# A change to a kernel

A Trainium2 kernel in Tile. Each change is traced through the code before it is run; then its result is given, and at the end why.

## The inputs

From the reference program:

~~~python
D_MODEL = 1024
BATCH = 1
SEQ = 1024
DEPTH = 1
GRID_W = 64
CTX_LEN = 256
N_MOD = 6
FNET_GROUPS = 8
FNET_GROUP_DIM = 64
FNET_WIDTH = FNET_GROUPS * FNET_GROUP_DIM
RET_HEADS = 8
RET_DK = 64
RET_DV = 64
RET_QK_WIDTH = RET_HEADS * RET_DK
RET_V_WIDTH = RET_HEADS * RET_DV
RET_CHUNK = 128
RET_DECAY_BASE = 5.0
IN_WIDTH = FNET_WIDTH + 2 * RET_QK_WIDTH + 2 * RET_V_WIDTH
IN_SPLITS = (FNET_WIDTH, FNET_WIDTH + RET_QK_WIDTH, FNET_WIDTH + 2 * RET_QK_WIDTH,
             FNET_WIDTH + 2 * RET_QK_WIDTH + RET_V_WIDTH)
MIX_WIDTH = FNET_WIDTH + RET_V_WIDTH
ROPE_BASE = 10000.0
N_EXPERTS = 32
TOP_K = 4
D_EXPERT = D_MODEL
SWIGLU_LIMIT = 7.0
SWIGLU_ALPHA = 1.702
MOE_BLOCK = 128
NORM_EPS = 1e-6
kernel_name = "hybrid_fnet_retention_moe_dit"
_first_inputs = setup_inputs
_narrow_inputs = setup_inputs
~~~

The reference program's inputs, by name, type and shape:

~~~text
x: float32 [1, 1024, 1024]
c: float32 [1, 1024]
ctx: float32 [1, 256, 1024]
c_ctx: float32 [1024]
mod_w: float32 [1, 1024, 6144]
mod_b: float32 [1, 6144]
norm_w: float32 [1, 2, 1024]
w_in: float32 [1, 1024, 2560]
w_out: float32 [1, 1024, 1024]
ret_decay: float32 [1, 2, 8]
ret_norm_w: float32 [1, 512]
router_w: float32 [1, 1024, 32]
router_b: float32 [1, 32]
expert_w1: float32 [1, 32, 1024, 2048]
expert_b1: float32 [1, 32, 2048]
expert_w2: float32 [1, 32, 1024, 1024]
expert_b2: float32 [1, 32, 1024]
final_norm_w: float32 [1024]
~~~

## The kernel

This version passes the check below. Parts that the changes do not touch are left out, as marked.

~~~python
from collections import defaultdict, deque
from contextlib import ExitStack
import numpy as np
import concourse.bass as bass
import concourse.tile as tile
from concourse import mybir
F32 = mybir.dt.float32
F32R = mybir.dt.float32r
BF = mybir.dt.bfloat16
F16 = mybir.dt.float16
I32 = mybir.dt.int32
U32 = mybir.dt.uint32
AF = mybir.ActivationFunctionType
OP = mybir.AluOpType
AX = mybir.AxisListType
PS = bass.MemoryType.PSUM
EPS = 1e-6
D = 1024
NT = 8
NCT = 2
NE = 32
# ... lines 22 to 52 left out
    z = np.zeros((64, 64))
    cc, sc = np.cos(a) / 256, np.sin(a) / 256
    c["chan"] = np.stack([np.block([[cc, z], [z, cc]]), np.block([[sc, z], [z, sc]])], axis=1)
    pos = np.arange(1024)
    row, col = (pos // 64).astype(np.float32), (pos % 64).astype(np.float32)
    fr = np.float32(10000.0) ** (-np.arange(16, dtype=np.float32) / np.float32(16))
    ang = np.concatenate([row[:, None] * fr, col[:, None] * fr], axis=1).astype(np.float32).astype(np.float64)
    cs = np.stack([np.cos(ang), np.sin(ang)], axis=1)
    c["rope"] = cs.reshape(8, 128, 2, 32).transpose(1, 0, 2, 3)
    i = np.arange(128)
    d = (i[None, :] - i[:, None]).astype(np.float64)
    misc = np.zeros((128, 5, 128))
    misc[:, 0] = np.eye(128)
    misc[:, 1] = np.maximum(d, 0)
    misc[:, 2] = np.maximum(-d, 0)
    misc[:, 3] = d > 0
    misc[:, 4] = (i[:, None] // 32) == (i[None, :] // 32)
    c["misc"] = misc
    cols = np.zeros((128, 8))
    cols[:, 0] = i + 1
    cols[:, 1] = 128 - i
    cols[:, 2] = 127 - i
    cols[:, 3] = i
    cols[:, 4] = 128
    cols[:, 5] = i % 32
    cols[:, 6] = 1024 + i
    cols[:, 7] = i
    caps = np.asarray(CAPS)[i % 32]
    cols = np.concatenate([cols, caps[:, None], i[:, None] + 1024, i[:, None] + 1152], axis=1)
    c["cols"] = cols
    c["caps"] = np.tile(np.asarray(CAPS)[None], (128, 1))
    c["rows"] = np.tile(np.concatenate([np.arange(32), 1 + np.arange(CMAX), np.tile(ORDER, 4)])[None], (128, 1))
    return {k: np.ascontiguousarray(v, dtype=np.float32) for k, v in c.items()}
class K:
    def __init__(self, nc, tc, T, dump=None, upto=None):
        self.nc, self.tc, self.T = nc, tc, T
        self.dump, self.upto = dump, upto
    def dumpt(self, name, t):
        if self.dump is not None and name in self.dump:
            self.nc.sync.dma_start(self.dump[name], t)
    def rstd(self, out, ss, n):
        nc = self.nc
        nc.vector.tensor_scalar(out, ss, 1.0 / n, EPS, op0=OP.mult, op1=OP.add)
        nc.gpsimd.tensor_tensor(out, out, self.mhalf[:, 0:out.shape[1]], op=OP.pow)
    def rms(self, sm, src, scratch):
        nc = self.nc
        ss = sm.tile([128, 3], F32, name="ss")
        for hf in range(2):
            nc.scalar.activation(scratch[hf], src[hf], AF.Square, accum_out=ss[:, hf:hf + 1])
        nc.vector.tensor_add(ss[:, 0:1], ss[:, 0:1], ss[:, 1:2])
        self.rstd(ss[:, 2:3], ss[:, 0:1], D)
        return ss[:, 2:3]
    def build(self):
        nc, tc, T = self.nc, self.tc, self.T
        with ExitStack() as es:
            const = es.enter_context(tc.tile_pool(name="const", bufs=1))
            self.const = const
            sc = const.tile([128, 8, 2], F32, name="sc")
            nc.sync.dma_start(sc[:, :, 0], T["c"].rearrange("a (p k) -> (a p) k", k=8))
            nc.sync.dma_start(sc[:, :, 1], T["c_ctx"].rearrange("(p k) -> p k", k=8))
            self.sc = sc
            misc = const.tile([128, 5, 128], F32, name="misc")
            nc.scalar.dma_start(misc, T["misc"])
            cols = const.tile([128, 11], F32, name="cols")
            nc.scalar.dma_start(cols, T["cols"])
            self.misc, self.cols = misc, cols
            rows = const.tile([128, NE + CMAX + 128], F32, name="rows")
            nc.scalar.dma_start(rows, T["rows"])
            self.iota, self.places, self.order = rows[:, 0:NE], rows[:, NE:NE + CMAX], rows[:, NE + CMAX:]
            self.mhalf = const.tile([128, 8], F32, name="mhalf")
            nc.vector.memset(self.mhalf, -0.5)
            self.ident = misc[:, 0, :]
            self.m5c = const.tile([128, 8], F32, name="m5c")
            self.m5s = const.tile([128, 8], F32, name="m5s")
            self.M = const.tile([128, NT, NE], BF, name="M")
            self.G = const.tile([128, NT, NE], F32, name="G")
            self.Mc = const.tile([128, NT + 1, NE], BF, name="Mc")
            self.onb = const.tile([128, 128], BF, name="onb")
            self.tri = const.tile([128, 128], BF, name="tri")
            dram = es.enter_context(tc.tile_pool(name="dram", bufs=1, space=bass.MemoryType.DRAM))
# ... lines 133 to 140 stand in the diff
            self.moe()
    def mixer(self):
        nc, tc, T = self.nc, self.tc, self.T
        ident, cols, misc = self.ident, self.cols, self.misc
        with ExitStack() as es:
            p1 = es.enter_context(tc.tile_pool(name="p1", bufs=1))
            up = es.enter_context(tc.tile_pool(name="up", bufs=1))
            sm = es.enter_context(tc.tile_pool(name="sm", bufs=2))
            pm = es.enter_context(tc.tile_pool(name="pm", bufs=4, space=PS))
            pt = es.enter_context(tc.tile_pool(name="pt", bufs=2, space=PS))
            po = es.enter_context(tc.tile_pool(name="po", bufs=2, space=PS))
            with tc.manual_schedule():
                self.mixing(p1, up, sm, pm, pt, po)
    def mixing(self, p1, up, sm, pm, pt, po):
        nc, T = self.nc, self.T
        ident, cols, misc = self.ident, self.cols, self.misc
        def unit(dt=F32):
            return up.tile([128, 512], dt, name="u", bufs=NU)
        def half():
            return up.tile([128, 512], BF, name="h", bufs=NH)
        def pair():
            return [unit(), unit()]
        def bank(pool=pm, name="mm"):
            return pool.tile([128, 512], F32, name=name)
        def bcast(ap, off, n):
            return bass.AP(tensor=ap.tensor, offset=ap.offset + off, ap=[[0, 128], [1, n]])
        def h3(ap):
            return ap.rearrange("p (h d) -> p h d", h=8)
        def a4(ap):
            return ap.rearrange("p (a n) -> p a n", a=4)
        def wide(col, n):
            return col.unsqueeze(2).to_broadcast([128, col.shape[1], n])
        def parts(x):
            hi, lo = unit(F32R), half()
            nc.scalar.activation(hi, x, AF.Copy)
            nc.vector.tensor_sub(lo, x, hi)
            return hi, lo
        def top(ap):
            return ap.bitcast(BF)[:, 1::2]
        slots, fill = defaultdict(list), deque()
        self.tick, self.credit, self.rate = 0, 0.0, 0.0
        def at(n, f):
            slots[self.tick + n].append(f)
        def waiting():
            ready = [q for q in fill if q[2] <= self.npass] or [q for q in fill if q[2] == 99]
            return ready[0] if ready else None
        def step():
            self.tick += 1
            for f in slots.pop(self.tick, []):
                f()
            self.credit += self.rate
            while True:
                q = waiting()
                if q is None or q[0] > self.credit:
                    break
                fill.remove(q)
                self.credit -= q[0]
                q[1]()
            self.credit = min(self.credit, 0.8)
        def flush():
            while slots:
                for f in slots.pop(min(slots)):
                    f()
        def product(ps, lhs, rhs, late=0):
            n = len(lhs)
            todo = []
            for ks in (range(n - late), range(n - late, n)):
                todo += [(lhs[k][0], rhs[k][0]) for k in ks]
                todo += [(lhs[k][1], top(rhs[k][0])) for k in ks]
                todo += [(top(lhs[k][0]), rhs[k][1]) for k in ks]
            for i, (l, r) in enumerate(todo):
                nc.tensor.matmul(ps, l, r, start=i == 0, stop=i == 3 * n - 1)
                if i % 4 == 3:
                    step()
        loads = []
        self.npass = self.nload = self.nraw = 0
        def begin(w, n, rate, ahead=None):
            self.npass, self.rate = n, rate
            allow(n)
            if ahead:
# ... lines 221 to 228 left out
        def stream(src, use, gate=99):
# ... lines 230 to 249 left out
        def weights(src, gate, scale=None, order=range(8)):
            got = []
            for k in order:
                def use(raw, s=None if scale is None or k < 4 else scale[:, k - 4:k - 3]):
                    p = []
                    def upper():
                        p.append(unit(F32R))
                        if s is None:
                            nc.scalar.activation(p[0], raw, AF.Copy)
                        else:
                            nc.scalar.activation(p[0], raw, AF.Copy, scale=s)
                    def lower():
                        hi, lo = p[0], half()
                        if s is None:
# ... lines 264 to 278 left out
        for name, r0, n in (("mod_b", 0, 48), ("norm_w", 48, 16), ("ret_norm_w", 64, 4)):
            nc.scalar.dma_start(rows[r0:r0 + n, :], bass.AP(tensor=T[name].tensor, offset=T[name].offset, ap=[[128, n], [1, 128]]))
# ... lines 281 to 290 left out
        sel = p1.tile([4, 2], F32, name="sel")
        nc.vector.tensor_add(sel, ident[0:4, 0:2], ident[0:4, 2:4])
        ps = bank(pt, "tr")
        nc.tensor.transpose(ps[:, 0:68], rows, ident[0:68, 0:68])
# ... lines 295 to 307 left out
        def place(t, k):
            if t < NT:
                g = 0 if t in SETS[0] else 1
                i = SETS[g].index(t)
                if xT[k][g] is None:
                    xT[k][g] = unit()
                return xT[k][g][:, i * 128:i * 128 + 128]
            if cT[k // 2] is None:
# ... lines 316 to 340 left out
        def turned(t, g):
            ps = src[t, g] = a4(bank(pt, "tr"))
            for k in range(4):
                nc.tensor.transpose(ps[:, k, :], src[t][g][:, k * 128:(k + 1) * 128], ident)
        def placed(t, g, moded):
            ps = src[t, g]
            v = 0 if t < NT else 1
            for k in range(4):
# ... lines 349 to 355 left out
                else:
                    nc.scalar.activation(dst, ps[:, k, :], AF.Copy)
# ... lines 358 to 362 left out
        def mprod(i):
# ... lines 364 to 382 left out
            def turn():
                for q in range(4):
                    nc.tensor.matmul(mcol[:, 4 * j + q, :], p["r"][0:4, q * 128:q * 128 + 128], sel, start=j == 0 and q == 0, stop=True, skip_group_check=True)
# ... lines 386 to 421 left out
        rest = plan[fetched:]
# ... lines 423 to 434 left out
        for x in rest:
# ... lines 436 to 471 left out
        def roped(ps, t, dst):
            p4 = ps.rearrange("p (h a d) -> p h a d", h=8, a=2)
            d4 = dst.rearrange("p (h a d) -> p h a d", h=8, a=2)
            cb = rope[:, t, 0:1, :].to_broadcast([128, 8, 32])
            sb = rope[:, t, 1:2, :].to_broadcast([128, 8, 32])
# ... lines 477 to 483 left out
        def turn4(x, evac):
            ps = bank(pt, "tr")
            for a in range(4):
                nc.tensor.transpose(ps[:, a * 128:(a + 1) * 128], x[:, a * 128:(a + 1) * 128], ident)
# ... lines 488 to 497 left out
        msk = p1.tile([128, 16], I32, name="msk")
# ... lines 499 to 534 left out
        def double(p):
            nc.vector.tensor_tensor(dec[p], dec[p], ident[:, None, :].to_broadcast([128, 4, 128]), op=OP.add)
# ... lines 537 to 541 left out
        def query(t):
# ... lines 543 to 546 left out
            def piece():
                turn4(qr, lambda ps: nc.scalar.activation(qT[t], a4(ps), AF.Copy, scale=0.125))
# ... lines 549 to 593 left out
        def after(t, kk):
            kT, pr = None, [None, None]
            def turn():
                nonlocal kT
                kT = a4(unit())
                turn4(kk, lambda ps: nc.scalar.activation(kT, a4(ps), AF.Copy))
            def sums():
# ... lines 601 to 609 left out
                if t == NT:
                    st[NT + 1] = states()
                    for dr, dst in ((0, st[NT + 1][:, :, 0, :]), (1, st[NT][:, :, 1, :])):
                        for sl, blk in kvp[dr]:
                            nc.scalar.activation(dst[sl], blk, AF.Copy)
# ... lines 615 to 622 left out
                for sl, blk in kvp[1]:
                    nc.scalar.activation(st[t][sl, :, 1, :], blk, AF.Copy)
# ... lines 625 to 637 left out
            def inner():
# ... lines 639 to 643 left out
                nc.scalar.activation(oc[t], o, AF.Copy)
# ... lines 645 to 650 left out
        for t in order:
# ... lines 652 to 655 left out
            else:
                nc.scalar.activation(kk, ps, AF.Copy)
# ... lines 658 to 661 left out
        def scan(t):
# ... lines 663 to 669 left out
            nc.scalar.activation(S[:, :, 1, :], runb[t], AF.Copy)
# ... lines 671 to 712 left out
        def ended():
            while loads or fill:
                q = waiting()
                if q is None or q[2] != 99:
# ... lines 717 to 722 left out
        def spread(c, hf):
            d = diag[c, hf] = unit()
            for q in range(4):
                nc.vector.tensor_scalar(d[:, q * 128:(q + 1) * 128], ident, modc[:, c, 4 * hf + q:4 * hf + q + 1], None, op0=OP.mult)
# ... lines 727 to 732 left out
        def biases():
            ps = [bank(pt, "tr").rearrange("p (j e) -> p j e", e=NE) for _ in range(2)]
            for j in range(24):
# ... lines 736 to 740 left out
                nc.tensor.transpose(ps[j // 16][:, j % 16, :], u, ident[0:NE, 0:NE])
            for q in range(2):
# ... lines 743 to 745 left out
                nc.scalar.activation(dj[:, 0:8, :], ps[0][:, 0:8, es], AF.Copy, scale=ALPHA)
                nc.vector.tensor_scalar(dj[:, 8:16, :], ps[0][:, 8:16, es], 1.0, None, op0=OP.add)
                nc.vector.scalar_tensor_tensor(dj[:, 16:24, :], ps[1][:, 0:8, es], ALPHA, self.m5c.unsqueeze(2).to_broadcast([128, 8, 16]), op0=OP.mult, op1=OP.mult)
# ... lines 749 to 760 left out
        for t in (0, 4, 1, 5, 2, 6, 3, 7):
            ps = proj(wf, t)
            if t < 4:
                zlo[t] = unit()
                nc.scalar.activation(zlo[t], ps, AF.Copy)
            else:
                for par, op in ((0, OP.add), (1, OP.subtract)):
                    u = unit()
                    nc.vector.tensor_tensor(u, zlo[t - 4], ps, op=op)
                    eo[t - 4, par] = parts(u)
# ... lines 771 to 774 left out
        for (c, hf), d in diag.items():
# ... lines 776 to 778 left out
            nc.scalar.activation(modr[c][hf], ps, AF.Copy)
# ... lines 780 to 782 left out
        def channels(ct, U, V):
# ... lines 784 to 788 left out
            nc.scalar.activation(b, pb, AF.Copy)
            f0, f1 = fr[ct] = pair()
            for par in range(2):
                sl = slice(par * 256, par * 256 + 256)
                nc.vector.tensor_sub(f0[:, par::2], pa[:, sl], b[:, sl])
# ... lines 794 to 796 left out
        for ct in range(4):
            cs = slice(ct * 128, (ct + 1) * 128)
            U, V = unit(), unit()
            for par in range(2):
                ps = bank()
                product(ps, [(eo[k, par][0][:, cs], eo[k, par][1][:, cs]) for k in range(4)], dft[4 * par:4 * par + 4])
                nc.scalar.activation(U[:, par * 256:par * 256 + 256], ps[:, 0:256], AF.Copy)
                nc.vector.tensor_copy(V[:, par * 256:par * 256 + 256], ps[:, 256:512])
# ... lines 805 to 822 left out
        def norm2(t, x):
# ... lines 824 to 830 left out
            def turn(g):
                def evac(ps):
                    xT[g] = a4(unit())
                    nc.scalar.activation(xT[g], a4(ps), AF.Copy)
# ... lines 835 to 871 left out
    def top4(self, t, lps, rs, rb, sm):
# ... lines 873 to 882 left out
        nc.vector.tensor_tensor(oh, self.iota[:, None, :].to_broadcast([128, 4, NE]), i8f.unsqueeze(2).to_broadcast([128, 4, NE]), op=OP.is_equal)
# ... lines 884 to 893 left out
        nc.vector.tensor_mul(oh, oh, e4.unsqueeze(2).to_broadcast([128, 4, NE]))
        nc.vector.tensor_reduce(self.G[:, t, :], oh.rearrange("p k e -> p e k"), axis=AX.X, op=OP.add)
    def routing(self, rp):
        nc, T = self.nc, self.T
        const, misc, cols, ident = self.late, self.misc, self.cols, self.ident
        self.prk = const.tile([128, NT, NE], F32, name="prk")
        self.grk = const.tile([128, NT, NE], F32, name="grk")
        self.aux = const.tile([128, NT, NE, 6], BF, name="aux")
        self.eid = const.tile([1, NE], I32, name="eid")
        self.nblk = const.tile([1, 1], I32, name="nblk")
        spare = self.wp.tile([128, 512], F32, name="raw", bufs=NRAW)
        capr = rp.tile([128, NE], F32, name="capr")
        nc.gpsimd.dma_start(capr, T["caps"])
        for t in range(NT):
            nc.gpsimd.memset(self.aux[:, t, :, 0], 128.0 * t)
        nc.gpsimd.memset(self.aux[:, :, :, 2], 1.0)
        nc.gpsimd.tensor_copy(self.aux[:, :, :, 1], cols[:, 7:8].unsqueeze(2).to_broadcast([128, NT, NE]))
        onb, tri = self.onb, self.tri
        mc4 = rp.tile([128, 4, NE], BF, name="mc4")
        nc.vector.tensor_copy(mc4, self.Mc[:, NT:NT + 1, :].to_broadcast([128, 4, NE]))
        pq = self.ph.tile([128, 2, 512], F32, name="ph")
        cnt, cntc = pq[:, 0, :], pq[:, 1, :]
        nc.tensor.matmul(cnt[:, 0:NE], onb, self.Mc[:, NT, :], start=True, stop=True)
        nc.tensor.matmul(cntc[:, 0:1], mc4.rearrange("p a e -> p (a e)"), onb[:, 0:1], start=True, stop=True)
        pr = self.ph.tile([128, 2, 512], F32, name="ph")
        pos = pr[:, 0, :]
        nc.tensor.matmul(pos[:, 0:256], tri, self.M.rearrange("p t e -> p (t e)"), start=True, stop=False)
        nc.tensor.matmul(pos[:, 0:256], onb, self.Mc[:, 0:NT, :].rearrange("p t e -> p (t e)"), start=False, stop=True)
        key = rp.tile([128, NE], F32, name="key")
        nc.vector.scalar_tensor_tensor(key, cnt[:, 0:NE], 32.0, self.iota, op0=OP.mult, op1=OP.subtract)
        keyc = rp.tile([128, 3], F32, name="keyc")
        nc.vector.scalar_tensor_tensor(keyc[:, 0:1], cntc[:, 0:1], 32.0, cols[:, 5:6], op0=OP.mult, op1=OP.subtract)
        scr = rp.tile([128, NE], F32, name="scr")
        nc.vector.tensor_scalar(scr, key, keyc[:, 0:1], None, op0=OP.is_gt, op1=OP.add, accum_out=keyc[:, 1:2])
        R = rp.tile([128, 128], F32, name="R")
        nc.vector.scalar_tensor_tensor(R, self.order, keyc[:, 1:2], misc[:, 4, :], op0=OP.is_equal, op1=OP.mult)
        er = pr[:, 1, :]
        nc.tensor.matmul(er[0:1, 0:NE], cols[0:NE, 5:6], R[0:NE, 0:NE], start=True, stop=True)
        nc.vector.tensor_copy(self.eid, er[0:1, 0:NE])
        pm = rp.tile([128, NT, NE], F32, name="pm")
        nc.vector.scalar_tensor_tensor(pm.rearrange("p t e -> p (t e)"), pos[:, 0:256], 1.0, self.M.rearrange("p t e -> p (t e)"), op0=OP.add, op1=OP.mult)
        def ranked(src, sT, put):
            ps = self.ph.tile([128, 2, 512], F32, name="ph")
            for g in range(2):
                nc.tensor.transpose(ps[:, 0, g * 128:(g + 1) * 128], src[:, 4 * g:4 * g + 4, :].rearrange("p t e -> p (t e)"), ident)
            nc.scalar.activation(sT, ps[:, 0, 0:256], AF.Copy)
            for g in range(2):
                nc.tensor.matmul(ps[:, 1, g * 128:(g + 1) * 128], sT[:, g * 128:(g + 1) * 128], R, start=g == 0, stop=True, skip_group_check=True)
            put(ps[:, 1, 0:256].rearrange("p (t e) -> p t e", t=NT))
        ranked(pm, spare[:, 0:256], lambda ps: nc.vector.tensor_copy(self.prk, ps))
        yield
        ranked(self.G, spare[:, 256:512], lambda ps: nc.vector.tensor_scalar(self.grk, ps, 1.0 / ALPHA, None, op0=OP.mult))
        self.parts3(self.aux[:, :, :, 3:6], self.grk, rp)
        cc = rp.tile([128, 1], F32, name="cc")
        nc.vector.tensor_copy(cc, cntc[:, 0:1])
        yield
        nb = rp.tile([NE, 4], F32, name="nb")
        er2 = self.px.tile([128, 4, 128], F32, name="px")
        nc.tensor.matmul(er2[0:NE, 0, 0:1], R[0:NE, 0:NE], cc[0:NE, :], start=True, stop=True)
        ecol = rp.tile([NE, 128], F32, name="ecol")
        nc.vector.tensor_copy(ecol, cols[0:NE, 5:6].to_broadcast([NE, 128]))
        eib = self.px.tile([128, 4, 128], F32, name="px")
        nc.tensor.matmul(eib[:, 0, 0:NE], ecol, R[0:NE, 0:NE], start=True, stop=True)
        nc.vector.tensor_sub(nb[:, 0:1], er2[0:NE, 0, 0:1], cols[0:NE, 8:9])
        ebr = rp.tile([128, NE], F32, name="ebr")
        nc.vector.tensor_copy(ebr, eib[:, 0, 0:NE])
        t128 = rp.tile([NE, 8], F32, name="t128")
        nc.vector.tensor_scalar(t128, self.places[0:NE, 0:8], 128.0, -128.0, op0=OP.mult, op1=OP.add)
        nc.vector.tensor_scalar(t128, t128, nb[:, 0:1], None, op0=OP.is_lt, op1=OP.add, accum_out=nb[:, 1:2])
        tri32 = rp.tile([NE, NE], F32, name="tri32")
        nc.vector.tensor_add(tri32, misc[0:NE, 3, 0:NE], ident[0:NE, 0:NE])
        nbw = rp.tile([NE, 128], F32, name="nbw")
        nc.vector.tensor_copy(nbw, nb[:, 1:2].to_broadcast([NE, 128]))
        yield
        cum = self.px.tile([128, 4, 128], F32, name="px")
        nc.tensor.matmul(cum[:, 0, 0:NE], nbw, tri32, start=True, stop=True)
        cumi = rp.tile([128, NE + 1], F32, name="cumi")
        nc.vector.memset(cumi[:, 0:1], 0.0)
        nc.vector.tensor_copy(cumi[:, 1:], cum[:, 0, 0:NE])
        nc.vector.tensor_copy(self.nblk, cumi[0:1, NE:NE + 1])
        tb = rp.tile([128, 4], F32, name="tb")
        nc.vector.tensor_scalar(scr, cumi[:, 1:], cols[:, 7:8], None, op0=OP.is_le, op1=OP.add, accum_out=tb[:, 0:1])
        ohr = rp.tile([128, NE], F32, name="ohr")
        nc.vector.tensor_scalar(ohr, self.iota, tb[:, 0:1], None, op0=OP.is_equal)
        bs = rp.tile([128, NE], F32, name="bs")
        nc.vector.tensor_scalar(bs, cumi[:, 0:NE], cols[:, 7:8], -128.0, op0=OP.subtract, op1=OP.mult)
        nc.vector.tensor_add(bs, bs, capr)
        nc.vector.tensor_mul(bs, bs, ohr)
        nc.vector.tensor_reduce(tb[:, 1:2], bs, axis=AX.X, op=OP.add)
# ... lines 983 to 992 stand in the diff
        r1 = pool.tile(list(src.shape), F32, name="r1")
        nc.vector.tensor_copy(dst[..., 0], src)
        nc.vector.tensor_sub(r1, src, dst[..., 0])
        nc.vector.tensor_copy(dst[..., 1], r1)
        nc.vector.tensor_sub(dst[..., 2], r1, dst[..., 1])
    def moe(self):
        nc, tc, T = self.nc, self.tc, self.T
        with ExitStack() as es:
            self.late = es.enter_context(tc.tile_pool(name="late", bufs=1))
            self.wp = es.enter_context(tc.tile_pool(name="wp", bufs=1))
            self.ep = es.enter_context(tc.tile_pool(name="ep", bufs=2))
            self.es_ = es.enter_context(tc.tile_pool(name="esm", bufs=2))
            self.px = es.enter_context(tc.tile_pool(name="px", bufs=2, space=PS))
            self.ph = es.enter_context(tc.tile_pool(name="ph", bufs=3, space=PS))
            rp = es.enter_context(tc.tile_pool(name="rp", bufs=1))
            fin = self.late.tile([128, D], F32, name="fin")
            with tc.manual_schedule():
                self.experts(self.routing(rp))
                nc.scalar.dma_start(fin, bass.AP(tensor=T["final_norm_w"].tensor, offset=T["final_norm_w"].offset, ap=[[0, 128], [1, D]]))
            self.overflow()
            sums = []
            for t in range(NT // 2):
                sums.append(self.wp.tile([128, 2, D], F32, name="raw", bufs=NRAW))
                for i in range(2):
                    nc.sync.dma_start(sums[t][:, i, :], self.acc[(2 * t + i) * 128:(2 * t + i + 1) * 128, :])
            for t in range(NT):
                a = sums[t // 2][:, t % 2, :]
                sq = self.ep.tile([128, D], F32, name="orow", bufs=2)
                ss = self.es_.tile([128, 3], F32, name="ss")
                nc.scalar.activation(sq, a, AF.Square, accum_out=ss[:, 0:1])
                self.rstd(ss[:, 1:2], ss[:, 0:1], D)
                nc.vector.scalar_tensor_tensor(a, a, ss[:, 1:2], fin, op0=OP.mult, op1=OP.mult)
                nc.sync.dma_start(T["out"][0, t * 128:(t + 1) * 128, :], a)
    def experts(self, routing):
        nc, T = self.nc, self.T
        STEPS = [(q, s) for q in range(4) for s in range(2)] + [(4, 0), (5, 0), (4, 1), (5, 1)]
        U = [(r, q, s) for r in range(NE) for q, s in STEPS]
        raw, low, info, B, X, A, Y, pss = {}, {}, {}, {}, {}, {}, {}, {}
        reg = {}
        self.loaded = 0
        freed = set()
        def load(u):
            r, q, s = U[u]
            if u % 12 == 0:
                reg[r] = nc.sync.value_load(self.eid[0:1, r:r + 1], min_val=0, max_val=NE - 1)
                B[r] = self.es_.tile([128, 24], F32, name="bias", bufs=3)
            raw[u] = self.block(reg[r], q, s)
            if u % 12 == 0:
                nc.sync.dma_start(B[r], self.biasd[:, bass.ds(reg[r], 1), :].rearrange("p a j -> p (a j)"))
        def loads(spare=0):
            while self.loaded < len(U) and (self.loaded < NRAW - spare or self.loaded - NRAW in freed):
                load(self.loaded)
                self.loaded += 1
        def lower(u):
            if u < len(U):
# ... lines 1048 to 1058 stand in the diff
            ip = self.px.tile([128, 2, 2, 8], F32, name="px")
            if inf is None:
                inf = self.es_.tile([128, 2, 2, 8], F32, name="inf", bufs=3)
            k = len(rs)
            first = True
            for b in range((w + 127) // 128):
                m = min(128, w - 128 * b)
                for i, r in enumerate(rs):
                    for t in range(NT):
                        nc.tensor.matmul(ip[0:m, i, b, lo:hi], sels[i][:, t, b * 128:b * 128 + m], self.aux[:, t, r, lo:hi], start=first, stop=t == NT - 1, skip_group_check=True)
                        first = False
            if not lo:
                idx = self.es_.tile([128, 2, 2], I32, name="idx", bufs=3)
            for b in range((w + 127) // 128):
                m = min(128, w - 128 * b)
                f = inf[0:m, 0:k, b, :]
                nc.vector.tensor_copy(f[:, :, lo:hi], ip[0:m, 0:k, b, lo:hi])
                if not lo:
                    nc.vector.tensor_scalar(f[:, :, 6], f[:, :, 2], 1.0, self.cols[0:m, 9 + b:10 + b], op0=OP.subtract, op1=OP.mult)
                    nc.vector.tensor_sub(f[:, :, 6], f[:, :, 0], f[:, :, 6])
                    nc.vector.tensor_add(idx[0:m, 0:k, b], f[:, :, 6], f[:, :, 1])
                if hi > 3:
                    nc.vector.tensor_add(f[:, :, 7], f[:, :, 3], f[:, :, 4])
                    nc.vector.tensor_add(f[:, :, 7], f[:, :, 7], f[:, :, 5])
            if not lo:
                for i, r in enumerate(rs):
                    info[r] = [(min(128, CAPS[r] - b * 128), idx[:, i, b:b + 1], inf[:, i, b, 7:8]) for b in range((CAPS[r] + 127) // 128)]
            return inf
        rows = {}
        def gather(r):
            for b, (m, idx, gate) in enumerate(info[r]):
                rows[r, b] = self.ep.tile([128, D], F32, name="rows")
                nc.gpsimd.indirect_dma_start(out=rows[r, b][0:m, :], out_offset=None, in_=self.Hd, in_offset=bass.IndirectOffsetOnAxis(ap=idx[0:m, :], axis=0))
        def turn(r):
            if r >= NE:
                return []
            n = CAPS[r]
            X[r] = self.ep.tile([128, 8, 3, n], F16, name="xT", bufs=2)
            out = []
            for b, (m, _, _) in enumerate(info[r]):
                parted = [(0, 4), (4, 8)] if m > 64 else [(0, 8)]
                out += [lambda b=b, m=m, ks=ks: self.turn(rows[r, b], X[r], ks, b, m) for ks in parted]
            return out
        def run(q):
            while q:
                q.pop(0)()
        def finish(r):
            if r < 0:
                return []
            out = {}
            def step(b, m, idx, gate, h):
                if h == 0:
                    out[b] = self.ep.tile([128, D], F32, name="orow", bufs=2)
                ps = self.px.tile([128, 4, 128], F32, name="px")
                for k in range(4):
                    nc.tensor.transpose(ps[0:m, k, :], Y[r][:, 4 * h + k, b * 128:b * 128 + m], self.ident)
                def rest():
                    nc.scalar.activation(out[b][0:m, h * 512:(h + 1) * 512], ps[0:m].rearrange("p a n -> p (a n)"), AF.Copy, scale=gate[0:m, :])
                    if h:
                        nc.gpsimd.indirect_dma_start(out=self.acc, out_offset=bass.IndirectOffsetOnAxis(ap=idx[0:m, :], axis=0), in_=out[b][0:m, :], in_offset=None, compute_op=OP.add)
                return rest
            return [lambda b=b, m=m, idx=idx, gate=gate, h=h: step(b, m, idx, gate, h) for b, (m, idx, gate) in enumerate(info[r]) for h in range(2)]
        sels = {}
# ... lines 1122 to 1135 stand in the diff
        gather(1)
        for u in range(1, AHEAD):
            lower(u)
        for r in (2, 3):
            sels[r] = select(r)
        pend, side, rest = [], [], []
        for u, (r, q, s) in enumerate(U):
            n, t = CAPS[r], u % 12
            bias = lambda j, r=r: B[r][:, j:j + 1]
            if t == 0:
                A[r] = self.ep.tile([128, 8, 3, n], F16, name="act", bufs=1)
                side = finish(r - 1)
            if t == 7:
                side = turn(r + 1)
            if t == 8:
                Y[r] = self.ep.tile([128, 8, n], F32, name="yT", bufs=1)
            if not s:
                pss[r, q] = self.ph.tile([128, 2, 512], F32, name="ph")
            ps = pss[r, q]
# ... lines 1155 to 1160 stand in the diff
            if t == 8:
# ... lines 1162 to 1177 stand in the diff
                if r + 2 < NE:
                    gather(r + 2)
        run(rest)
        for stages in pend:
            run(stages)
        for st in finish(NE - 1):
            st()()
    def block(self, e, q, s):
        src = self.T["expert_w1" if q < 4 else "expert_w2"][0][bass.ds(e, 1)].rearrange("a (k p) n -> (a p) k n", p=128)
        c0 = 512 * (q % 4)
        raw = self.wp.tile([128, 4, 512], F32, name="raw", bufs=NRAW)
        self.nc.sync.dma_start(raw, src[:, 4 * s:4 * s + 4, c0:c0 + 512])
        return raw
    def lower(self, raw):
        lo = self.wp.tile([128, 4, 512], F16, name="lo", bufs=NLO)
        most = self.es_.tile([128, 1], F32, name="most", bufs=2)
        flat = lambda t: t.rearrange("p k n -> p (k n)")
        self.nc.vector.tensor_tensor_reduce(flat(lo), flat(raw), flat(raw).bitcast(BF)[:, 1::2], LIFT, 0.0, OP.subtract, OP.max, most)
        return lo
    def product(self, ps, raw, lo, s, x, n, pairs):
        nc = self.nc
        if pairs:
            up = raw.bitcast(BF).rearrange("p k (c m g h) -> p k c g m h", c=2, g=2, h=2)[:, :, :, :, :, 1]
            dn = lo.rearrange("p k (c m g) -> p k c g m", c=2, g=2)
        else:
            up = raw.bitcast(BF).rearrange("p k (c g m h) -> p k c g m h", c=2, g=2, h=2)[:, :, :, :, :, 1]
            dn = lo.rearrange("p k (c g m) -> p k c g m", c=2, g=2)
        for w, parts in ((up, (0, 1)), (dn, (2,))):
            for c in range(2):
                for g in range(2):
                    o = ps[:, c, g * n:g * n + n]
                    for k in range(4):
                        for i in parts:
                            nc.tensor.matmul(o, w[:, k, c, g, :], x[:, 4 * s + k, i, :], start=not (s or i or g or k), stop=s == 1 and i == 2 and k == 3, skip_group_check=True)
    def turn(self, rows, xT, span, b, m):
        nc = self.nc
        k0, k1 = span
        ps = self.px.tile([128, k1 - k0, 512 // (k1 - k0)], F32, name="px")
        for k in range(k0, k1):
            nc.tensor.transpose(ps[:, k - k0, 0:m], rows[0:m, k * 128:(k + 1) * 128], self.ident[0:m, 0:m])
        def rest():
            src, c0 = ps[:, :, 0:m], b * 128
            hi, lo, sm = (xT[:, k0:k1, i, c0:c0 + m] for i in range(3))
            nc.scalar.activation(hi, src, AF.Copy, scale=SX)
            nc.scalar.activation(sm, src, AF.Copy, scale=SX / LIFT)
            nc.vector.scalar_tensor_tensor(lo, src, SX, hi, op0=OP.mult, op1=OP.subtract)
        return rest
    def swiglu(self, ps, q, act, n, bias):
        nc = self.nc
        lin = self.es_.tile([128, 2, CMAX], F32, name="lin", bufs=2)
        glu = self.es_.tile([128, 2, CMAX], F32, name="glu", bufs=2)
        js = slice(2 * q, 2 * q + 2)
        def one():
            for c in range(2):
                nc.scalar.activation(lin[:, c, 0:n], ps[:, c, n:2 * n], AF.Identity, scale=1.0 / SX, bias=bias(8 + 2 * q + c))
            for c in range(2):
                nc.scalar.activation(glu[:, c, 0:n], ps[:, c, 0:n], AF.Silu, scale=ALPHA / SX, bias=bias(2 * q + c))
            nc.vector.tensor_scalar(lin[:, :, 0:n], lin[:, :, 0:n], 8.0, -6.0, op0=OP.min, op1=OP.max)
        def two():
            nc.vector.scalar_tensor_tensor(lin[:, :, 0:n], glu[:, :, 0:n], C7, lin[:, :, 0:n], op0=OP.min, op1=OP.mult)
        def three():
            hi, lo, sm = (act[:, js, i, :] for i in range(3))
            nc.scalar.activation(hi, lin[:, :, 0:n], AF.Copy, scale=SA)
            nc.scalar.activation(sm, lin[:, :, 0:n], AF.Copy, scale=SA / LIFT)
            nc.vector.scalar_tensor_tensor(lo, lin[:, :, 0:n], SA, hi, op0=OP.mult, op1=OP.subtract)
        return [one, two, three]
    def yout(self, ps, j0, yT, n, bias):
        def one():
            for i in range(4):
                j = j0 + i
                self.nc.scalar.activation(yT[:, j, :], ps[:, i // 2, i % 2 * n:i % 2 * n + n], AF.Identity, bias=bias(16 + j), scale=self.m5s[:, j:j + 1])
        return [one]
    def expert(self, n, e, fetched, bias):
        nc = self.nc
        xT, blocks = fetched
        def sums(q, x):
            ps = self.ph.tile([128, 2, 512], F32, name="ph")
            for s in range(2):
                raw = self.block(e, q, s)
                self.product(ps, raw, self.lower(raw), s, x, n, q < 4)
            return ps
        act = self.ep.tile([128, 8, 3, n], F16, name="act", bufs=1)
        for q in range(4):
            for st in self.swiglu(sums(q, xT), q, act, n, bias):
                st()
        yT = self.ep.tile([128, 8, n], F32, name="yT", bufs=1)
        for q in range(4, 6):
            for st in self.yout(sums(q, act), 4 * (q - 4), yT, n, bias):
                st()
        for b, (m, idx, inf) in enumerate(blocks):
            o = self.ep.tile([128, D], F32, name="orow", bufs=2)
            for g in range(2):
                ps = self.px.tile([128, 4, 128], F32, name="px")
                for k in range(4):
                    nc.tensor.transpose(ps[0:m, k, :], yT[:, 4 * g + k, b * 128:b * 128 + m], self.ident)
                nc.scalar.activation(o[0:m, g * 512:(g + 1) * 512], ps[0:m].rearrange("p a n -> p (a n)"), AF.Copy, scale=inf[0:m, 7:8])
            nc.gpsimd.indirect_dma_start(out=self.acc, out_offset=bass.IndirectOffsetOnAxis(ap=idx[0:m, 0:1], axis=0), in_=o[0:m, :], in_offset=None, compute_op=OP.add)
    def fetch(self, n, sel, aux):
        nc, cols = self.nc, self.cols
        xT = self.ep.tile([128, 8, 3, n], F16, name="xT", bufs=2)
        ip = self.px.tile([128, 8], F32, name="px")
        for t in range(NT):
            nc.tensor.matmul(ip[:, 0:6], sel[:, t, :], aux(t), start=t == 0, stop=t == NT - 1)
        inf = self.es_.tile([128, 8], F32, name="info")
        idx = self.es_.tile([128, 1], I32, name="idxo")
        nc.vector.tensor_copy(inf[:, 0:6], ip[:, 0:6])
        nc.vector.tensor_scalar(inf[:, 6:7], inf[:, 2:3], 1.0, cols[:, 9:10], op0=OP.subtract, op1=OP.mult)
        nc.vector.tensor_sub(inf[:, 6:7], inf[:, 0:1], inf[:, 6:7])
        nc.vector.tensor_add(idx, inf[:, 6:7], inf[:, 1:2])
        nc.vector.tensor_add(inf[:, 7:8], inf[:, 3:4], inf[:, 4:5])
        nc.vector.tensor_add(inf[:, 7:8], inf[:, 7:8], inf[:, 5:6])
        rows = self.ep.tile([128, D], F32, name="rows")
        nc.gpsimd.indirect_dma_start(out=rows, out_offset=None, in_=self.Hd, in_offset=bass.IndirectOffsetOnAxis(ap=idx[:, 0:1], axis=0))
        for g in range(2):
            self.turn(rows, xT, (4 * g, 4 * g + 4), 0, 128)()
        return xT, [(128, idx, inf)]
    def overflow(self):
        nc, tc, T = self.nc, self.tc, self.T
# ... lines 1296 to 1304 stand in the diff
            pc = self.es_.tile([128, 2, NT], F32, name="pc")
            for i, src in enumerate((self.prk, self.grk)):
                nc.vector.tensor_mul(tmp, src, oh[:, None, :].to_broadcast([128, NT, NE]))
                nc.vector.tensor_reduce(pc[:, i, :], tmp, axis=AX.X, op=OP.add)
            nc.vector.tensor_scalar(pc[:, 0, :], pc[:, 0, :], par[:, 1:2], None, op0=OP.subtract)
            aux = self.es_.tile([128, NT, 6], BF, name="auxo")
            nc.vector.tensor_copy(aux[:, :, 0:3], self.aux[:, :, 0, 0:3])
            self.parts3(aux[:, :, 3:6], pc[:, 1, :], self.es_)
            sel = self.ep.tile([128, NT, 128], BF, name="sel", bufs=3)
            for t in range(NT):
                nc.vector.tensor_scalar(sel[:, t, :], self.places[:, 0:128], pc[:, 0, t:t + 1], None, op0=OP.is_equal)
            f = self.fetch(128, sel, lambda t: aux[:, t, :])
            e = nc.sync.value_load(ei[0:1, 0:1], min_val=0, max_val=NE - 1)
            bo = self.es_.tile([128, 24], F32, name="bias", bufs=3)
            nc.sync.dma_start(bo, self.biasd[:, bass.ds(e, 1), :].rearrange("p a j -> p (a j)"))
            self.expert(128, e, f, lambda j: bo[:, j:j + 1])
INPUTS = ["x", "c", "ctx", "c_ctx", "mod_w", "mod_b", "norm_w", "w_in", "w_out", "ret_decay", "ret_norm_w",
          "router_w", "router_b", "expert_w1", "expert_b1", "expert_w2", "expert_b2", "final_norm_w"]
def kernel(**inputs):
    import concourse.bacc as bacc
    from concourse.bass_utils import run_bass_kernel_spmd
    nc = bacc.Bacc("TRN2", target_bir_lowering=False, num_devices=1)
    arrays = {f"in_{n}_dram": np.ascontiguousarray(inputs[n]) for n in INPUTS}
    T = {n: nc.dram_tensor(f"in_{n}_dram", arrays[f"in_{n}_dram"].shape, F32, kind="ExternalInput").ap() for n in INPUTS}
    for n, a in constants().items():
        arrays[f"const_{n}"] = a
        T[n] = nc.dram_tensor(f"const_{n}", a.shape, F32, kind="ExternalInput").ap()
    T["out"] = nc.dram_tensor("out_0_dram", (1, 1024, D), F32, kind="ExternalOutput").ap()
    with tile.TileContext(nc) as tc:
        K(nc, tc, T).build()
    r = run_bass_kernel_spmd(nc, [arrays], core_ids=[0])
    return r.results[0]["out_0_dram"]
~~~

## The check

Each version is built for the chip and then run in the instruction-level simulator with its race detector on. The run must end, and the outputs must be finite and agree with the reference within bounds. A version can fail by a data race, a semaphore race, a deadlock, NaN or inf, wrong values, a read of memory that it has not written, or a refusal by the build. The simulator fills memory that was never written with NaN and refuses most reads of bytes that still belong to an earlier tile. Tile gives a tile its slot at its first write; tiles of one tag take their slots in the order in which the code first writes them, while other ready work may be reordered; a deadlock over slots is found when the kernel is built.

## Change 1, to the kernel above

~~~diff
--- before.py
+++ after.py
@@ -133,8 +133,7 @@
             self.Hd = dram.tile([1280, D], F32, name="Hd")
             self.acc = dram.tile([1280, D], F32, name="acc")
             self.biasd = dram.tile([128, NE, 24], F32, name="biasd")
-            self.tab = dram.tile([128, 4], F32, name="tab")
-            self.tabi = dram.tile([128, 1], I32, name="tabi")
+            self.tab = dram.tile([4, 128], F32, name="tab")
             self.mixer()
             if self.upto == "mixer":
                 return
@@ -983,10 +982,11 @@
         nc.vector.tensor_mul(scr, ebr, ohr)
         nc.vector.tensor_reduce(tb[:, 2:3], scr, axis=AX.X, op=OP.add)
         nc.vector.memset(tb[:, 3:4], 0.0)
-        nc.scalar.dma_start(self.tab, tb)
-        tbi = rp.tile([128, 1], I32, name="tbi")
-        nc.vector.tensor_copy(tbi, tb[:, 2:3])
-        nc.scalar.dma_start(self.tabi, tbi)
+        tbt = self.px.tile([128, 4, 128], F32, name="px")
+        nc.tensor.transpose(tbt[0:4, 0, :], tb, ident)
+        tbr = rp.tile([4, 128], F32, name="tbr")
+        nc.scalar.activation(tbr, tbt[0:4, 0, :], AF.Copy)
+        nc.scalar.dma_start(self.tab, tbr)
         yield
     def parts3(self, dst, src, pool):
         nc = self.nc
@@ -1048,11 +1048,11 @@
                 low[u] = self.lower(raw[u])
         def width(r):
             return max(CAPS[r - r % 2:r - r % 2 + 2]) if r > 1 else CAPS[r]
-        def select(r, sel=None):
+        def select(r, engine=nc.gpsimd, sel=None):
             w = width(r)
             if sel is None:
                 sel = self.ep.tile([128, NT, CMAX], BF, name="sel", bufs=3)
-            nc.vector.tensor_tensor(sel[:, :, 0:w], self.places[:, None, 0:w].to_broadcast([128, NT, w]), self.prk[:, :, r:r + 1].to_broadcast([128, NT, w]), op=OP.is_equal)
+            engine.tensor_tensor(sel[:, :, 0:w], self.places[:, None, 0:w].to_broadcast([128, NT, w]), self.prk[:, :, r:r + 1].to_broadcast([128, NT, w]), op=OP.is_equal)
             return sel
         def batch(rs, sels, lo=0, hi=6, inf=None):
             w = width(rs[0])
@@ -1122,14 +1122,14 @@
         sel = self.wp.tile([128, NT, CMAX], BF, name="raw", bufs=NRAW)
         next(routing)
         loads(2)
-        sels[0] = select(0, sel)
+        sels[0] = select(0, nc.vector, sel)
         inf = batch([0], [sels[0]], 0, 3)
         gather(0)
         next(routing)
         batch([0], [sels[0]], 3, 6, inf)
         loads()
         lower(0)
-        sels[1] = select(1)
+        sels[1] = select(1, nc.vector)
         for st in turn(0):
             st()()
         batch([1], [sels[1]])
@@ -1155,6 +1155,7 @@
             self.product(ps, raw.pop(u), low.pop(u), s, X[r] if q < 4 else A[r], n, q < 4)
             freed.add(u)
             loads()
+            run(rest)
             lower(u + AHEAD)
             for st in [stages.pop(0) for stages in pend]:
                 st()
@@ -1162,16 +1163,15 @@
                 for stages in pend:
                     run(stages)
             pend = [stages for stages in pend if stages]
-            run(rest)
             if side and t not in (0, 6):
                 rest.append(side.pop(0)())
             if s:
                 pend.append(self.swiglu(ps, q, A[r], n, bias) if q < 4 else self.yout(ps, 4 * (q - 4), Y[r], n, bias))
-            if r == 0 and t in (3, 5):
+            if r == 2 and t in (3, 5):
                 next(routing)
             if t == 5 and r % 2 == 0 and r + 2 < NE:
                 batch([r + 2, r + 3], [sels[r + 2], sels[r + 3]])
-            if t == 6 and r + 4 < NE:
+            if t == 0 and r + 4 < NE:
                 sels[r + 4] = select(r + 4)
             if t == 11:
                 assert not side
@@ -1296,9 +1296,9 @@
         cnt = nc.values_load(self.nblk[0:1, 0:1], min_val=0, max_val=MAXB)
         with tc.For_i(0, cnt, 1) as b:
             par = self.es_.tile([128, 4], F32, name="par")
-            nc.sync.dma_start(par, self.tab[bass.ds(b, 1), :].to_broadcast([128, 4]))
+            nc.sync.dma_start(par, self.tab.rearrange("a b -> b a")[bass.ds(b, 1), :].to_broadcast([128, 4]))
             ei = self.es_.tile([1, 1], I32, name="ei")
-            nc.sync.dma_start(ei, self.tabi[bass.ds(b, 1), :])
+            nc.vector.tensor_copy(ei, par[0:1, 2:3])
             oh = self.es_.tile([128, NE], F32, name="oh")
             nc.vector.tensor_scalar(oh, self.iota, par[:, 0:1], None, op0=OP.is_equal)
             tmp = self.es_.tile([128, NT, NE], F32, name="tmp")
~~~

### Trace

1. Diff, in order.
 - `tab` becomes DRAM [4,128], and `tabi` goes.
 - The end of `routing` drops `tbi` and adds `tbt` (tag px, PSUM), a transpose, `tbr` (rp, [4,128]) and one DMA.
 - `select` gains `engine=nc.gpsimd`. Ranks 0 and 1 pass `nc.vector`, while ranks 2 and up use the default.
 - `run(rest)` moves ahead of `lower(u + AHEAD)`.
 - The last two `next(routing)` calls go from r=0 to r=2, t=3 and 5.
 - `select(r + 4)` moves from t=6 to t=0.
 - `overflow` reads `tab` through a transposed view and makes `ei` by a vector copy from `par`.

2. Is the table content the same? `tb` is [128,4]. Columns 0 to 2 are written by `accum_out` and two reduces, and column 3 by the memset. The transpose takes `tb` as [128,4] with `ident` [128,128] and gives [4,128] in `tbt[0:4, 0, :]`, 512 bytes inside one 2 KiB bank. Both sides are fp32, and the values are small integers or multiples of 128, all finite. ACT copies PSUM to `tbr`, all four rows. Entry (a, b) of `tab` is then column a of block b.

3. The reader: `self.tab.rearrange("a b -> b a")[bass.ds(b, 1), :]` gives four elements at step 128, starting at b, broadcast over 128 partitions. Then `par[p, a] = tab[a, b]`, as before. The SBUF side stays [128,4] with partitions in dim 0. The last dim of the source is strided, so each element is its own descriptor: the Trainium skill calls that slow, not wrong. A source may repeat. For b=0 the offsets are 0, 128, 256, 384. For a last b of MAXB-1 they stay inside 512 as long as MAXB is at most 128, which the old [128,4] table also required.

4. `ei`: `nc.vector.tensor_copy(ei, par[0:1, 2:3])` converts fp32 to int32. Column 2 is the sum of `ebr` times a one-hot, an integer from 0 to 31. The old code converted the same column into `tbi`. The sync engine's `value_load` now follows a DVE write instead of a DMA, and Tile tracks both as accesses of the tile. No printed line still names `tabi`.

5. Generator counts. `routing` yields after `prk`, after `cc`, after `nbw` and after the table. The callers are two before the loop plus r=2, t=3 and t=5: four in all, so no StopIteration. What does the later half need? It needs `R`, `cc`, `capr`, `scr` and `misc`, held in rp (bufs=1) or const. `cntc` was copied into `cc` before the second yield, so no ph tile stays open over the loop. `nblk` is read only in `overflow`, after r=2.

6. `select` on GpSimd. The inputs are `places` and `prk`, both SBUF, and the output is SBUF bf16. GpSimd's ban covers PSUM only, and there is none here. 0 and 1 are exact in bf16. `prk` is written by the vector engine, so no Pool instruction reads what another Q7 core has just written. The Trainium skill does not list which comparisons GpSimd takes in `tensor_tensor`, so `is_equal` there remains a build risk. The DVE port pair can block, which costs time only.

7. Slots of `sel`, bufs=3. Ranks 1, 2, 3 take three slots; rank 0 uses a raw tile.
 - r=0, t=0: rank 4 wants rank 1's slot, whose reader `batch([1])` is before the loop.
 - r=1: rank 5 wants rank 2's, read by `batch([2,3])` at r=0, t=5.
 - r=2: rank 6 wants rank 3's, read by the same batch.
 - r=3: rank 7 wants rank 4's, read at r=2, t=5.
 - r=27: rank 31 wants rank 28's, read at r=26, t=5.

 Every reader precedes the new writer. Each batch at even r uses `sels[r+2]` and `sels[r+3]`, from r=2 on made at r-2 and r-1, and for r=0 before the loop.

8. `run(rest)` earlier. A side step at trip u puts transposes in px, and its evacuation comes in trip u+1, before as after. The evacuation of `turn` writes `X[r+1]`. Its pops start at t=7, and it still runs after `product` of the next trip, so a pop at t=10 is evacuated at t=11, before the first use at the next t=0. `finish(r-1)` pops from t=1. The last `yout` of r-1 is appended at t=11 and runs in the pend loop at t=0, ahead of those transposes. Reordering `rest` against `lower` and `pend` shares no tile that these lines rely on.

9. Are px's two slots enough at r=2? At r=0 `finish(-1)` was empty, so nothing was pending at `next(routing)`. At r=2 `side = finish(1)`. With two blocks in `info[1]` (CAPS[1] above 128; its value is left out) there are four steps, at t=1 to 4. At t=3 the trip pops one, F, whose ACT read comes at t=4. Then `next(routing)` writes `er2` and `eib`. F and `er2` hold both slots, so `eib` must have one of theirs.

10. Does that close a cycle? On PE, the `eib` matmul waits for the release of F or of `er2`. F's accessors are the transposes, earlier on PE, and the ACT activation in `rest`. That activation also needs its `orow` slot, freed by a rank 0 scatter issued at r=1, and the gate from `inf`. Between `eib` and it in the code ACT gets nothing: the generator's third part is PE and DVE only, and t=4 begins with PE `product`, loads, then `run(rest)`. DVE waits for `eib` in the `ebr` copy, but the activation waits for nothing after that. The Pool queue's `select(6)` waits only for work of r=0. So ACT proceeds, F is released, and `eib` runs: a stall without a cycle if each engine keeps its own order. If `manual_schedule` required a slot to be free strictly in whole-program order, this would be a build deadlock. The printed lines do not show that rule.

11. At t=5, with four steps side is already empty and `rest` was run at the top of the trip. `cum`, `tbt` and the batch's `ip` then follow in turn. The readers of `cum` precede `tbt` by a trip of slots, and the read of `tbt` by ACT is coded before `ip`. Since `tbt` takes the slot after `cum`, neither waits for uncoded work.

12. Races: the DMA of `tab` on the scalar queue and its reads in the loop go through one DRAM tile, so Tile orders them by completion semaphore. PSUM collisions in px are ordered by bank. Space grows by 512 bytes in rp, less `tbi`; the total cannot be formed.

13. Weighing: the values agree, the generator is exhausted correctly, and the slots of `sel` recycle after their readers. The riskiest new access is the first write of `eib`, perhaps over F, closed by `run(rest)` at t=4, whose activation depends only on earlier work. The remaining doubts are a slot deadlock at build and `is_equal` on GpSimd. The forecast is a pass, with moderate confidence.

Verdict before the run: it passes the check (chance of passing: 60 in 100).

### Result

The version was refused by the build.

~~~text
AssertionError: tensor_tensor on nc.gpsimd: is_equal with in0 dt.float32, in1 dt.float32 and out dt.bfloat16 has no Pool-engine datapath: with a floating-point out the Pool engine runs only pow, or add, subtract and mult on floating-point inputs (neuron-cc: NCC_IBIR766 "the Pool engine only supports pow/add/subtract/mult for float TensorTensor", or NCC_IXCG966 / NCC_IXCG083 when in0 is a 32- or 64-bit integer); use nc.vector.tensor_tensor
  line 140, in build: self.moe()
  line 1010, in moe: self.experts(self.routing(rp))
  line 1140, in experts: sels[r] = select(r)
  line 1055, in select: engine.tensor_tensor(sel[:, :, 0:w], self.places[:, None, 0:w].to_broadcast([128, NT, w]), self.prk[:, :, r:r + 1].to_broadcast([128, NT, w]), op=OP.is_equal)
~~~

## Trying a fix

Step 6 left this as a build risk. The message names `is_equal` with both inputs float32 and a bfloat16 output: `places`, `prk` and `sel` in `select(r)`, called with the `nc.gpsimd` default. The comparison needs an engine that has it, so the default becomes `nc.vector`.

~~~diff
--- before.py
+++ after.py
@@ -1049,5 +1049,5 @@
         def width(r):
             return max(CAPS[r - r % 2:r - r % 2 + 2]) if r > 1 else CAPS[r]
-        def select(r, engine=nc.gpsimd, sel=None):
+        def select(r, engine=nc.vector, sel=None):
             w = width(r)
             if sel is None:
~~~

Ranks 0 and 1 already build this comparison on `nc.vector`, so every call of `select` is now legal, and each `sel` slot still recycles after its batch. The refusal may have hidden a px slot deadlock: at r=2, t=3 a `finish(1)` tile may be open while `er2` and `eib` are written. Separate engine orders should let one drain, and the table values agree, so a pass is more likely than not. Chance of passing: 77 in 100.

The patched version passed the check.

The run confirms that the comparison builds on `nc.vector`, and that the check finds no px slot deadlock or race in the patched version, which was not run on a chip. The patch cures the fault for the check. It gives up one part of the change: the masks of ranks 2 and up no longer go to GpSimd. The `engine` argument stays, although every call now selects `nc.vector`. The table, the generator calls and the earlier `select` stay.

## Why change 1 failed

The deciding rule is the one in the message: whether GpSimd takes a two-tensor operation depends on the operation and the dtypes, not only on where the operands lie. Before the change every mask from `select` was issued as `nc.vector.tensor_tensor`, and that engine kept the comparison legal. The first call to take the new default is the one for rank 2, in `for r in (2, 3)` ahead of the main loop, so the build stopped there.

On a chip. The build refuses this version, so no program exists and nothing reaches a chip.

The trace in hindsight. Step 6 held the fault: it left `is_equal` on Pool as "a build risk", and step 13 still forecast a pass, so the open question about a moved operation was outweighed without evidence. The printed code gave a warning: before the change its one printed Pool `tensor_tensor` is `op=OP.pow` in `rstd`, and the printed comparison masks (`oh`, `R`, `ohr`, `sel`) were made on `nc.vector`. That is no proof, but it marks the pair of operation and engine as new.

Step 6 was also loose in calling GpSimd's ban one on PSUM only.

Step 2 called the table's values small integers or multiples of 128 without support: column 1 adds an entry of `capr` to a multiple of 128, and the `CAPS` values are left out. The slip has no part in the failure.

The lines that write and read `eib` and the other px tiles are unchanged in the patched version, which passed, so no slot deadlock was found there. The `select(6)` that step 10 put on the Pool queue is on `nc.vector` in that version, so the run does not test that part of the step. Step 9's four steps depend on `CAPS[1]`, as it said.

To carry over. When an elementwise instruction moves from the vector engine to GpSimd, check the exact combination of instruction form, operation and input and output dtypes. By the message, a Pool `tensor_tensor` with a floating-point output may only be `pow`, or `add`, `subtract` or `mult` on floating-point inputs, so a comparison such as `is_equal` is refused there, while the build accepted the same comparison on `nc.vector` in this kernel.
